# One more seven-product unit in the first down-projection block, and a finer-grained final output store

A Trainium2 kernel in Tile, reviewed for correctness before it was run.

## The reference

~~~python
import math
import jax, jax.numpy as jnp
from jax import lax
import numpy as np
D_MODEL = 2048
BATCH = 1
SEQ = 256
DEPTH = 1
MEM_LEN = 256
D_FF = 5632
POOL_GROUPS = 4
POOL_GROUP_DIM = 128
POOL_WIDTH = POOL_GROUPS * POOL_GROUP_DIM
POOL_WINDOWS = (2, 4, 8, 16)
FOX_HEADS = 16
FOX_HEAD_DIM = 64
FOX_WIDTH = FOX_HEADS * FOX_HEAD_DIM
MEM_HEADS = 4
MEM_HEAD_DIM = 128
MEM_WIDTH = MEM_HEADS * MEM_HEAD_DIM
N_BRANCHES = 3
GATE_WIDTH = N_BRANCHES * D_MODEL
Q_BLOCK = 128
EPS = 1e-6
IN_SPLITS = (POOL_WIDTH, FOX_WIDTH, FOX_WIDTH, FOX_WIDTH, FOX_HEADS, MEM_WIDTH, GATE_WIDTH)
IN_WIDTH = sum(IN_SPLITS)
kernel_name = "hybrid_pool_fox_memxattn_macaron"
def rmsnorm(x, g):
    xf = x.astype(jnp.float32)
    y = xf * lax.rsqrt(jnp.mean(xf * xf, axis=-1, keepdims=True) + EPS)
    return (y * g.astype(jnp.float32)).astype(x.dtype)
def swiglu_half_ffn(x, norm_g, w_gate_up, w_down):
    h = rmsnorm(x, norm_g)
    gate, up = jnp.split(h @ w_gate_up, 2, axis=-1)
    return 0.5 * ((jax.nn.silu(gate) * up) @ w_down)
def causal_window_mean(u, w):
    S = u.shape[1]
    cs = jnp.cumsum(u.astype(jnp.float32), axis=1)
    lagged = jnp.pad(cs, ((0, 0), (w, 0), (0, 0)))[:, :S]
    count = jnp.minimum(jnp.arange(1, S + 1), w).astype(jnp.float32)
    return ((cs - lagged) / count[None, :, None]).astype(u.dtype)
def pool_mixer(u, pool_w, pool_scale):
    B, S, _ = u.shape
    groups = u.reshape(B, S, POOL_GROUPS, POOL_GROUP_DIM)
    pooled = jnp.stack([causal_window_mean(groups[:, :, g], POOL_WINDOWS[g])
                        for g in range(POOL_GROUPS)], axis=2)
    mixed = jnp.einsum('bsgc,gcd->bsgd', pooled - groups, pool_w)
    return mixed.reshape(B, S, POOL_WIDTH) * pool_scale
def forgetting_attention(q, k, v, log_f):
    B, S, H, Dh = q.shape
    c = jnp.cumsum(log_f, axis=1).transpose(0, 2, 1)
    scale = Dh ** -0.5
    outs = []
    for i in range(S // Q_BLOCK):
        q0, q1 = i * Q_BLOCK, (i + 1) * Q_BLOCK
        logits = jnp.einsum('bqhd,bkhd->bhqk', q[:, q0:q1], k[:, :q1]).astype(jnp.float32) * scale
        logits = logits + c[:, :, q0:q1, None] - c[:, :, None, :q1]
        causal = (q0 + jnp.arange(Q_BLOCK))[:, None] >= jnp.arange(q1)[None, :]
        logits = jnp.where(causal[None, None], logits, -jnp.inf)
        p = jax.nn.softmax(logits, axis=-1).astype(v.dtype)
        outs.append(jnp.einsum('bhqk,bkhd->bqhd', p, v[:, :q1]))
    return jnp.concatenate(outs, axis=1)
def memory_attention(q, k, v):
    scale = q.shape[-1] ** -0.5
    logits = jnp.einsum('bshd,bmhd->bhsm', q, k).astype(jnp.float32) * scale
    p = jax.nn.softmax(logits, axis=-1).astype(v.dtype)
    return jnp.einsum('bhsm,bmhd->bshd', p, v)
def setup_inputs(seed: int = 0) -> dict:
    key = jax.random.key(seed)
    ks = jax.random.split(key, 24)
    nrm = lambda k, shape, fan_in: jax.random.normal(k, shape, jnp.float32) * fan_in ** -0.5
    gain = lambda k, shape: 1.0 + 0.1 * jax.random.normal(k, shape, jnp.float32)
    L = DEPTH
    return {
        "x": jax.random.normal(ks[0], (BATCH, SEQ, D_MODEL), jnp.float32),
        "mem": jax.random.normal(ks[1], (BATCH, MEM_LEN, D_MODEL), jnp.float32),
        "ffn1_norm": gain(ks[2], (L, D_MODEL)),
        "ffn1_w_gate_up": nrm(ks[3], (L, D_MODEL, 2 * D_FF), D_MODEL),
        "ffn1_w_down": nrm(ks[4], (L, D_FF, D_MODEL), D_FF),
        "mix_norm": gain(ks[5], (L, D_MODEL)),
        "mem_norm": gain(ks[6], (L, D_MODEL)),
        "w_in": nrm(ks[7], (L, D_MODEL, IN_WIDTH), D_MODEL),
        "b_forget": 2.0 + 0.1 * jax.random.normal(ks[8], (L, FOX_HEADS), jnp.float32),
        "pool_w": nrm(ks[9], (L, POOL_GROUPS, POOL_GROUP_DIM, POOL_GROUP_DIM), POOL_GROUP_DIM),
        "pool_scale": gain(ks[10], (L, POOL_WIDTH)),
        "w_pool_up": nrm(ks[11], (L, POOL_WIDTH, D_MODEL), POOL_WIDTH),
        "fox_q_norm": gain(ks[12], (L, FOX_HEAD_DIM)),
        "fox_k_norm": gain(ks[13], (L, FOX_HEAD_DIM)),
        "w_fox_o": nrm(ks[14], (L, FOX_WIDTH, D_MODEL), FOX_WIDTH),
        "w_mem_kv": nrm(ks[15], (L, D_MODEL, 2 * MEM_WIDTH), D_MODEL),
        "mem_q_norm": gain(ks[16], (L, MEM_HEAD_DIM)),
        "mem_k_norm": gain(ks[17], (L, MEM_HEAD_DIM)),
        "w_mem_o": nrm(ks[18], (L, MEM_WIDTH, D_MODEL), MEM_WIDTH),
        "w_out": nrm(ks[19], (L, D_MODEL, D_MODEL), D_MODEL),
        "ffn2_norm": gain(ks[20], (L, D_MODEL)),
        "ffn2_w_gate_up": nrm(ks[21], (L, D_MODEL, 2 * D_FF), D_MODEL),
        "ffn2_w_down": nrm(ks[22], (L, D_FF, D_MODEL), D_FF),
    }
def reference(x, mem, ffn1_norm, ffn1_w_gate_up, ffn1_w_down, mix_norm, mem_norm, w_in,
              b_forget, pool_w, pool_scale, w_pool_up, fox_q_norm, fox_k_norm, w_fox_o,
              w_mem_kv, mem_q_norm, mem_k_norm, w_mem_o, w_out,
              ffn2_norm, ffn2_w_gate_up, ffn2_w_down):
    B, S, _ = x.shape
    M = mem.shape[1]
    split_idx = list(np.cumsum(IN_SPLITS)[:-1])
    for l in range(DEPTH):
        x = x + swiglu_half_ffn(x, ffn1_norm[l], ffn1_w_gate_up[l], ffn1_w_down[l])
        h = rmsnorm(x, mix_norm[l])
        u_pool, q_f, k_f, v_f, f_logit, q_m, gate_logit = jnp.split(h @ w_in[l], split_idx, axis=-1)
        y_pool = pool_mixer(u_pool, pool_w[l], pool_scale[l]) @ w_pool_up[l]
        q_f = rmsnorm(q_f.reshape(B, S, FOX_HEADS, FOX_HEAD_DIM), fox_q_norm[l])
        k_f = rmsnorm(k_f.reshape(B, S, FOX_HEADS, FOX_HEAD_DIM), fox_k_norm[l])
        v_f = v_f.reshape(B, S, FOX_HEADS, FOX_HEAD_DIM)
        log_f = jax.nn.log_sigmoid(f_logit.astype(jnp.float32) + b_forget[l].astype(jnp.float32))
        y_fox = forgetting_attention(q_f, k_f, v_f, log_f).reshape(B, S, FOX_WIDTH) @ w_fox_o[l]
        k_m, v_m = jnp.split(rmsnorm(mem, mem_norm[l]) @ w_mem_kv[l], 2, axis=-1)
        q_m = rmsnorm(q_m.reshape(B, S, MEM_HEADS, MEM_HEAD_DIM), mem_q_norm[l])
        k_m = rmsnorm(k_m.reshape(B, M, MEM_HEADS, MEM_HEAD_DIM), mem_k_norm[l])
        v_m = v_m.reshape(B, M, MEM_HEADS, MEM_HEAD_DIM)
        y_mem = memory_attention(q_m, k_m, v_m).reshape(B, S, MEM_WIDTH) @ w_mem_o[l]
        g_pool, g_fox, g_mem = jnp.split(jax.nn.sigmoid(gate_logit), N_BRANCHES, axis=-1)
        merged = g_pool * y_pool + g_fox * y_fox + g_mem * y_mem
        x = x + merged @ w_out[l]
        x = x + swiglu_half_ffn(x, ffn2_norm[l], ffn2_w_gate_up[l], ffn2_w_down[l])
    return x
_drawn_inputs = setup_inputs
def setup_inputs(seed=0):
    import zlib
    import numpy as np
    out = dict(_drawn_inputs(seed))
    spreads = {}
    factors = {'mem_norm': 7.967,
     'b_forget': 44.968,
     'fox_q_norm': 4.115,
     'fox_k_norm': 3.579,
     'mem_q_norm': 8.0,
     'mem_k_norm': 8.0,
     'pool_scale': 5.07,
     'ffn2_norm': 5.899}
    for name, (base, spread) in spreads.items():
        noise = np.random.default_rng([zlib.crc32(name.encode()), seed]).standard_normal(out[name].shape)
        drawn = base * np.exp(spread * noise) if base else spread * noise
        out[name] = __import__('jax').numpy.asarray(drawn.astype(out[name].dtype))
    for name, factor in factors.items():
        out[name] = (out[name] * factor).astype(out[name].dtype)
    return out
~~~

## The kernel before

This version passed the check below.

~~~python
from collections import deque
from contextlib import ExitStack
import concourse.bass as bass
import concourse.tile as tile
from concourse import mybir
from concourse._compat import with_exitstack
from concourse.masks import make_identity
F32 = mybir.dt.float32
F32R = mybir.dt.float32r
I32 = mybir.dt.int32
AF = mybir.ActivationFunctionType
ALU = mybir.AluOpType
AX = mybir.AxisListType
P = 128
T = 2
S = 256
D = 2048
KD = D // P
FF = 5632
NFC = FF // 512
DOWN = (2, 5, 8, 11, 14)
EARLY = (0, 3, 1, 4, 2, 5, 6, 7)
MIXED = (3, 0, 4, 1, 5, 2, 6, 7)
KF = FF // P
EPS = 1e-6
WINDOWS = (2, 4, 8, 16)
MASKED = -1e30
MAGIC = float(0x5F3759DF)
@with_exitstack
def hybrid_layer(
    ctx: ExitStack,
    tc: tile.TileContext,
    x,
    mem,
    ffn1_norm,
    ffn1_w_gate_up,
    ffn1_w_down,
    mix_norm,
    mem_norm,
    w_in,
    b_forget,
    pool_w,
    pool_scale,
    w_pool_up,
    fox_q_norm,
    fox_k_norm,
    w_fox_o,
    w_mem_kv,
    mem_q_norm,
    mem_k_norm,
    w_mem_o,
    w_out,
    ffn2_norm,
    ffn2_w_gate_up,
    ffn2_w_down,
    out,
):
    nc = tc.nc
    PSUM = bass.MemoryType.PSUM
    cp = ctx.enter_context(tc.tile_pool(name="cp", bufs=1))
    pp = ctx.enter_context(tc.tile_pool(name="pg", bufs=30))
    wp = ctx.enter_context(tc.tile_pool(name="wp", bufs=3))
    tp = ctx.enter_context(tc.tile_pool(name="tp", bufs=8))
    st = ctx.enter_context(tc.tile_pool(name="st", bufs=2))
    mp = ctx.enter_context(tc.tile_pool(name="mp", bufs=8, space=PSUM))
    dp = ctx.enter_context(tc.tile_pool(name="dp", bufs=1, space=bass.MemoryType.DRAM))
    side = deque()
    pause = [lambda: None]
    def tick():
        if side:
            side.popleft()()
    def drain():
        while side:
            tick()
    def page(shape, dtype, name):
        return pp.tile([P, *shape], dtype, tag="p", name=name)
    def pages(n, shape, dtype, name):
        return [page(shape, dtype, name) for _ in range(n)]
    def bank(name):
        return mp.tile([P, 512], F32, tag="m", name=name)
    def temp(shape, name, dtype=F32):
        return tp.tile([P, *shape], dtype, tag="t", name=name)
    def aux(shape, name):
        return mp.tile([P, *shape], F32, tag="m", name=name)
    xv = x[0].rearrange("(t p) d -> p t d", p=P)
    xc = pages(4, [T, 512], F32, "xc")
    def load_x(c0, n):
        tc.keep_in_program_order(
            nc.sync.dma_start(out=xc[c0 // 512][:, :, c0 % 512 : c0 % 512 + n], in_=xv[:, :, c0 : c0 + n])
        )
    load_x(0, 256)
    rows0 = cp.tile([16, P], F32, name="rows0")
    nc.scalar.dma_start(out=rows0, in_=ffn1_norm[0].rearrange("(k p) -> k p", p=P))
    warm = temp([512], "warm")
    nc.gpsimd.memset(warm, 0.0)
    act = st.tile([P, 1], F32, tag="act", name="act", bufs=1)
    nc.scalar.activation(act, warm[:, :1], AF.Silu)
    pwarm = aux([512], "pwarm")
    for _ in range(2):
        nc.tensor.matmul(pwarm, warm[:, :P], warm, start=True, stop=True)
    ident = cp.tile([P, P], F32, name="ident")
    make_identity(nc, ident)
    cols0 = cp.tile([P, 16], F32, name="cols0")
    pcols0 = aux([16], "pcols0")
    nc.tensor.transpose(pcols0, rows0, ident[:16, :16])
    nc.vector.tensor_copy(cols0, pcols0)
    tri = cp.tile([P, S], F32, name="tri")
    nc.gpsimd.memset(tri, 1.0)
    nc.gpsimd.affine_select(
        out=tri, in_=tri, pattern=[[1, S]], compare_op=ALU.is_ge, fill=0.0, base=0, channel_multiplier=-1
    )
    mask = cp.tile([P, P], F32, name="mask")
    nc.gpsimd.memset(mask, 0.0)
    nc.gpsimd.affine_select(
        out=mask, in_=mask, pattern=[[-1, P]], compare_op=ALU.is_ge, fill=MASKED, base=0, channel_multiplier=1
    )
    inv = cp.tile([P, 16], F32, name="inv")
    nc.gpsimd.iota(
        inv, pattern=[[1, 16]], base=1, channel_multiplier=0, allow_small_or_imprecise_dtypes=True
    )
    cols = cp.tile([P, 56], F32, name="cols")
    bforget = cp.tile([P, 16], F32, name="bforget")
    rows = cp.tile([56, P], F32, name="rows")
    def small_loads():
        nc.vector.reciprocal(inv, inv)
        for i, g in enumerate((mix_norm, mem_norm, ffn2_norm)):
            nc.scalar.dma_start(out=rows[16 * i : 16 * i + 16, :], in_=g[0].rearrange("(k p) -> k p", p=P))
        nc.scalar.dma_start(out=rows[48:52, :], in_=pool_scale[0].rearrange("(k p) -> k p", p=P))
        for i, g in enumerate((fox_q_norm, fox_k_norm)):
            for r in range(2):
                nc.scalar.dma_start(out=rows[52 + i : 53 + i, 64 * r : 64 * r + 64], in_=g)
        for i, g in enumerate((mem_q_norm, mem_k_norm)):
            nc.scalar.dma_start(out=rows[54 + i : 55 + i, :], in_=g)
        nc.scalar.dma_start(out=bforget, in_=b_forget[0].partition_broadcast(P))
    def small_cols():
        pcols = aux([56], "pcols")
        nc.tensor.transpose(pcols, rows, ident[:56, :56])
        nc.vector.tensor_copy(cols, pcols)
    G_FFN1 = cols0
    G_MIX, G_MEM, G_FFN2 = (cols[:, 16 * i : 16 * i + 16] for i in range(3))
    G_POOL = cols[:, 48:52]
    G_FQ, G_FK, G_MQ, G_MK = (cols[:, 52 + i : 53 + i] for i in range(4))
    def rsqrt(ss, n, scale, name):
        v = st.tile([P, n], F32, tag=f"v{n}", name=name + "v")
        nc.vector.tensor_scalar(v, ss, scale, EPS, ALU.mult, ALU.add)
        y = st.tile([P, n], F32, tag=f"y{n}", name=name + "y", bufs=3)
        a = st.tile([P, n], F32, tag=f"a{n}", name=name + "a")
        ai = a.bitcast(I32)
        nc.vector.tensor_scalar(ai, v.bitcast(I32), 1, None, ALU.logical_shift_right)
        nc.vector.tensor_scalar(y.bitcast(I32), ai, -1.0, MAGIC, ALU.mult, ALU.add)
        for _ in range(3):
            nc.vector.tensor_tensor(a, y, y, ALU.mult)
            nc.vector.scalar_tensor_tensor(a, a, -0.5, v, ALU.mult, ALU.mult)
            nc.vector.scalar_tensor_tensor(y, a, 1.5, y, ALU.add, ALU.mult)
        return y
    def split(dst, j0, nj, src, gain=None):
        h, lo = dst[:, j0 : j0 + nj, 0, :], dst[:, j0 : j0 + nj, 1, :]
        if gain is None:
            nc.scalar.activation(h, src, AF.Copy)
            nc.vector.tensor_tensor(lo, src, h.bitcast(F32), ALU.subtract)
        else:
            nc.scalar.activation(h, src, AF.Copy, scale=gain)
            nc.vector.scalar_tensor_tensor(lo, src, gain, h.bitcast(F32), ALU.mult, ALU.subtract)
    def to_lhs_part(tiles, jj, src, gains, name):
        dst = page([2, 2, S], F32R, name)
        tiles.append(dst)
        ps = aux([2, S], name)
        for j in range(2):
            for t in range(T):
                k = 2 * jj + j
                nc.tensor.transpose(ps[:, j, t * P : (t + 1) * P], src(t)[:, k * P : (k + 1) * P], ident)
        if gains is None or isinstance(gains, float):
            split(dst, 0, 2, ps, gains)
        else:
            for j in range(2):
                k = 2 * jj + j
                split(dst, j, 1, ps[:, j : j + 1, :], gains[:, k : k + 1])
    def to_lhs(tiles, src, gains, name):
        return [lambda jj=jj: to_lhs_part(tiles, jj, src, gains, name) for jj in range(2)]
    def lhs_of(tiles):
        return lambda k, part, t: tiles[k // 2][:, k % 2, part, t * P : (t + 1) * P]
    def form_page(forms, tiles, j):
        xp = tiles[j]
        v, f = temp([2, S], "fv"), temp([4, P], "ff")
        nc.vector.tensor_tensor(v, xp[:, :, 0, :].bitcast(F32), xp[:, :, 1, :].bitcast(F32), ALU.add)
        a12, a22, a11, a21 = (v[:, kk, t * P : (t + 1) * P] for kk in range(2) for t in range(T))
        nc.vector.tensor_tensor(f[:, 0, :], a21, a22, ALU.subtract)
        nc.vector.tensor_tensor(f[:, 1, :], f[:, 0, :], a11, ALU.subtract)
        nc.vector.tensor_tensor(f[:, 2, :], a11, a21, ALU.subtract)
        nc.vector.tensor_tensor(f[:, 3, :], f[:, 1, :], a12, ALU.add)
        dst = page([2, 4, P], F32R, "form")
        nc.scalar.activation(dst[:, 0, :, :], f, AF.Copy)
        nc.vector.tensor_tensor(dst[:, 1, :, :], f, dst[:, 0, :, :].bitcast(F32), ALU.subtract)
        forms[j] = dst
    def parts(n):
        return (
            wp.tile([P, n], F32R, tag="wh", name="wh", bufs=5),
            wp.tile([P, n], F32R, tag="wl", name="wl", bufs=5),
        )
    def cut(dst, src):
        nc.scalar.activation(dst[0], src, AF.Copy)
        nc.vector.tensor_tensor(dst[1], src, dst[0].bitcast(F32), ALU.subtract)
    def add_product(ps, sides, wt, col, start, stop):
        for q, (part, i) in enumerate(((0, 0), (1, 0), (0, 1))):
            nc.tensor.matmul(
                ps, sides[part], wt[i][:, col : col + 512], start=start and q == 0, stop=stop and q == 2
            )
    def pair_group(w, c0, c1, lhs, forms, order, seven=None, hook=None, early=False):
        seven = list(forms) if seven is None else seven
        at = [i for i, u in enumerate(order) if u in seven]
        acc, terms = {}, {}
        def into(key, last):
            if key not in acc:
                acc[key] = bank("mm")
                return acc[key], True, last
            return acc[key], False, last
        for i, u in enumerate(order):
            end = i == len(order) - 1
            if hook:
                hook(i, u)
            raw = wp.tile([P, 2, 2, 512], F32, tag="raw", name="raw")
            for n, cc in enumerate((c0, c1)):
                nc.sync.dma_start(
                    out=raw[:, n, :, :],
                    in_=w[2 * u * P : (2 * u + 2) * P, cc : cc + 512].rearrange("(k p) c -> p k c", p=P),
                )
            if u not in seven:
                for n in range(2):
                    wt = parts(1024)
                    cut(wt, raw[:, n, :, :].rearrange("p k c -> p (k c)"))
                    for t in range(T):
                        for kk in range(2):
                            ps, start, stop = into((t, n), end and kk == 1)
                            add_product(ps, [lhs(2 * u + kk, q, t) for q in range(2)], wt, kk * 512, start, stop)
                    if not at or i > at[-1] or 1 < i < at[0] or (early and i == 0):
                        tick()
                continue
            last = i == at[-1]
            s = raw.rearrange("p n k c -> p (n k) c")
            plain = parts(1024)
            cut(plain, s[:, 0:2, :].rearrange("p s c -> p (s c)"))
            ta, tb = page([2, 512], F32, "ta"), page([2, 512], F32, "tb")
            nc.vector.tensor_tensor(ta, s[:, 3:4, :].to_broadcast([P, 2, 512]), s[:, 1:3, :], ALU.add)
            ha = (page([1024], F32R, "hah"), page([1024], F32R, "hal"))
            cut(ha, ta.rearrange("p s c -> p (s c)"))
            plain2 = parts(512)
            cut(plain2, s[:, 2, :])
            nc.vector.tensor_tensor(tb[:, 0, :], ta[:, 0, :], s[:, 2, :], ALU.add)
            nc.vector.tensor_tensor(tb[:, 1, :], tb[:, 0, :], s[:, 0, :], ALU.add)
            hb = (page([1024], F32R, "hbh"), page([1024], F32R, "hbl"))
            cut(hb, tb.rearrange("p s c -> p (s c)"))
            fm = lambda m: [forms[u][:, q, m, :] for q in range(2)]
            xq = lambda kk, t: [lhs(2 * u + kk, q, t) for q in range(2)]
            for key, sides, wt, col in (
                ("p1", xq(1, 0), plain, 512),
                ((0, 0), xq(0, 0), plain, 0),
                ("p5", fm(0), ha, 0),
                ("p7", fm(2), ha, 512),
                ((0, 1), fm(3), plain2, 0),
                ("p6", fm(1), hb, 0),
                ((1, 0), xq(0, 1), hb, 512),
            ):
                ps, start, stop = into(key, last if isinstance(key, str) else end)
                add_product(ps, sides, wt, col, start, stop)
            if last:
                a, u3, u4, v = (temp([512], n) for n in ("ua", "u3", "u4", "uv"))
                nc.scalar.activation(a, acc["p1"], AF.Copy)
                nc.vector.tensor_tensor(u3, acc["p6"], a, ALU.add)
                nc.vector.tensor_tensor(u4, acc["p5"], u3, ALU.subtract)
                nc.vector.tensor_tensor(u3, acc["p7"], u3, ALU.add)
                nc.vector.tensor_tensor(v, acc["p5"], u3, ALU.subtract)
                terms = {(0, 0): a, (1, 0): u3, (0, 1): u4, (1, 1): v}
        return acc, terms
    def mm_group(w, c0, kt, lhs, cols=((0, 512),), before=None):
        ncol = sum(n for _, n in cols)
        per, half = 2048 // ncol, 1024 // ncol
        ps = [[bank("mm") for _ in cols] for _ in range(T)]
        cuts = [0, 1, 2, 3, 4, 6, *range(8, kt + 1, per)] if before else [*range(0, kt, per), kt]
        for k0, k1 in zip(cuts, cuts[1:]):
            nk = k1 - k0
            if k0 % per == 0:
                whole = wp.tile([P, per, ncol], F32, tag="raw", name="raw")
            raw = whole[:, k0 % per : k0 % per + nk, :]
            load = nc.sync.dma_start(
                out=raw,
                in_=w[k0 * P : (k0 + nk) * P, c0 : c0 + ncol].rearrange("(k p) c -> p k c", p=P),
            )
            if before:
                tc.keep_in_program_order(load)
            if before:
                before(k0)
            for h0 in range(0, nk, half):
                nh = min(half, nk - h0)
                wh, wl = (b.rearrange("p (k c) -> p k c", c=ncol) for b in parts(half * ncol))
                rv, hv, lv = raw[:, h0 : h0 + nh, :], wh[:, :nh, :], wl[:, :nh, :]
                nc.scalar.activation(hv, rv, AF.Copy)
                nc.vector.tensor_tensor(lv, rv, hv.bitcast(F32), ALU.subtract)
                for t in range(T):
                    for kk in range(nh):
                        k = k0 + h0 + kk
                        for i, (o, n) in enumerate(cols):
                            for q, (part, wt) in enumerate(((0, wh), (0, wl), (1, wh))):
                                nc.tensor.matmul(
                                    ps[t][i][:, :n],
                                    lhs(k, part, t),
                                    wt[:, kk, o : o + n],
                                    start=k == 0 and q == 0,
                                    stop=k == kt - 1 and q == 2,
                                )
                tick()
        return ps
    def sumsq(ss, t, c, src):
        junk = temp([512], "junk")
        return nc.scalar.activation(junk, src, AF.Square, accum_out=ss[:, t, c : c + 1])
    def row_rstd(ss, name):
        r = st.tile([P, T], F32, tag="rr", name=name + "r")
        nc.vector.tensor_reduce(r, ss, axis=AX.X, op=ALU.add)
        return rsqrt(r, T, 1.0 / D, name)
    def sums(acc, terms, n):
        return [([terms[t, n]] if terms else []) + [acc[t, n]] for t in range(T)]
    class Stream:
        def __init__(self, views):
            self.views, self.cur = views, {}
        def load(self, c):
            self.cur[c] = page([T, 512], F32, "xr")
            nc.sync.dma_start(out=self.cur[c], in_=self.views[c])
        def added(self, c, ps):
            xr = self.cur.pop(c)
            for t in range(T):
                for one in ps[t]:
                    nc.vector.tensor_tensor(xr[:, t, :], one, xr[:, t, :], ALU.add)
            return xr
    def residual(old, gains, name):
        ss = st.tile([P, T, 4], F32, tag="ss", name=name + "ss")
        kept = dp.tile([4, P, T * 512], F32, name=name + "d")
        tiles, rs = [], []
        def cb(c, ps):
            xr = old.added(c, ps)
            side.extend(to_lhs(tiles, lambda t: xr[:, t, :], gains[:, 4 * c : 4 * c + 4], name))
            for t in range(T):
                sumsq(ss, t, c, xr[:, t, :])
            nc.sync.dma_start(out=kept[c], in_=xr.rearrange("p t n -> p (t n)"))
            if c == 3:
                rs.append(row_rstd(ss, name))
        return cb, tiles, rs, Stream([kept[c].rearrange("p (t n) -> p t n", t=T) for c in range(4)])
    def form_steps(forms, tiles, n=3):
        return [lambda j=j: form_page(forms, tiles, j) for j in range(n)]
    def ffn(lx, forms, rs, wgu, wd, stream, cb, before=None):
        hid, flat = [], {}
        hdram = dp.tile([NFC - 1, P, 4 * S], F32, tag="hd", name="hd", bufs=2)
        rh = st.tile([P, T], F32, tag="rh", name="rh")
        def put(c, hd):
            dst = []
            def turn(jj):
                if jj == 0:
                    dst.append(page([4, S], F32, "hf"))
                ps = aux([2, S], "hid")
                for j in range(2):
                    for t in range(T):
                        k = 2 * jj + j
                        nc.tensor.transpose(ps[:, j, t * P : (t + 1) * P], hd[t][:, k * P : (k + 1) * P], ident)
                nc.scalar.activation(dst[0][:, 2 * jj : 2 * jj + 2, :], ps, AF.Copy)
                if jj == 1:
                    nc.sync.dma_start(out=hdram[c], in_=dst[0].rearrange("p k s -> p (k s)"))
            return [lambda: turn(0), lambda: turn(1)]
        def get(c):
            if c < NFC - 1:
                flat[c] = page([4, S], F32, "hg")
                nc.sync.dma_start(out=flat[c].rearrange("p k s -> p (k s)"), in_=hdram[c])
        def use(c):
            if c < NFC - 1:
                f = flat.pop(c)
                for jj in range(2):
                    hid.append(page([2, 2, S], F32R, "hid"))
                    split(hid[-1], 0, 2, f[:, 2 * jj : 2 * jj + 2, :])
        def gated(c, gate, up):
            hd = []
            for t in range(T):
                s = gate[t]
                if c == 0:
                    s = temp([512], "sg")
                nc.scalar.activation(s, gate[t], AF.Silu, scale=rs[0][:, t : t + 1])
                h = temp([512], "hd") if c == 0 else up[t]
                nc.vector.scalar_tensor_tensor(h, up[t], rh[:, t : t + 1], s, ALU.mult, ALU.mult)
                hd.append(h)
            return hd
        pa = mm_group(wgu, 0, KD, lx, before=before)
        nc.vector.tensor_scalar(rh, rs[0], 0.5, None, ALU.mult)
        pb = mm_group(wgu, FF, KD, lx)
        hd = gated(0, [pa[t][0] for t in range(T)], [pb[t][0] for t in range(T)])
        side.extend(put(0, hd))
        for c in range(1, NFC):
            if c == NFC - 1:
                side.extend(put_last)
            acc, terms = pair_group(wgu, c * 512, FF + c * 512, lx, forms, MIXED)
            for n in range(2):
                for t in range(T):
                    d = terms[t, n]
                    nc.vector.tensor_tensor(d, acc[t, n], d, ALU.add)
            hd = gated(c, [terms[t, 0] for t in range(T)], [terms[t, 1] for t in range(T)])
            if c < NFC - 1:
                side.extend(put(c, hd))
            if c == NFC - 2:
                put_last = [lambda: get(0), lambda: get(1)]
        drain()
        use(0)
        last = to_lhs(hid, lambda t: hd[t], None, "hid")
        down = {}
        def first_block(i, u):
            if u % 2 == 0:
                c = u // 2
                if c + 2 < NFC - 1:
                    get(c + 2)
                if c + 1 < NFC - 1:
                    use(c + 1)
                elif c + 1 == NFC - 1:
                    for f in last:
                        f()
            if u + 1 in DOWN:
                form_page(down, hid, u + 1)
            if i == 17:
                stream.load(0)
                stream.load(1)
        def second_block(i, u):
            if i in (3, 5):
                form_page(down, hid, 9 if i == 3 else 12)
            if i == 17:
                stream.load(2)
                stream.load(3)
        lh = lhs_of(hid)
        ps, terms = pair_group(wd, 0, 512, lh, down, range(KF // 2), DOWN, first_block)
        side.extend(pause * 6)
        for n in range(2):
            cb(n, sums(ps, terms, n))
        rest = [u for u in range(15) if u not in DOWN]
        more = (*DOWN, 9, 12)
        rest = [u for u in rest if u not in more]
        order = [*range(16, 22), rest[0], *(u for both in zip(more, rest[1:]) for u in both), 15]
        ps, terms = pair_group(wd, 1024, 1536, lh, down, order, more, second_block)
        side.extend(pause * 2)
        for n in range(2):
            cb(2 + n, sums(ps, terms, n))
    ss0 = st.tile([P, T, 4], F32, tag="ss", name="ss0")
    tiles0, rs0 = [], []
    def prepare(c, jj):
        to_lhs_part(tiles0, jj, lambda t: xc[c][:, t, :], G_FFN1[:, 4 * c : 4 * c + 4], "x0")
    def before(k0):
        if k0 == 0:
            prepare(0, 0)
        elif k0 == 1:
            load_x(256, 256)
        elif k0 == 3:
            load_x(512, 512)
        elif k0 == 6:
            load_x(1024, 512)
        elif k0 == 8:
            load_x(1536, 512)
    def row_sums(cs):
        for c in cs:
            for t in range(T):
                tc.keep_in_program_order(sumsq(ss0, t, c, xc[c][:, t, :]))
    side.extend(pause + [lambda: prepare(0, 1)] + pause)
    for c in range(1, 4):
        side.append(lambda c=c: prepare(c, 0))
        side.append(lambda c=c: prepare(c, 1))
    side.append(lambda: row_sums(range(4)) or rs0.append(row_rstd(ss0, "x0")))
    forms0 = {}
    side.extend(form_steps(forms0, tiles0))
    side.append(small_loads)
    side.extend(pause * 3 + [small_cols])
    s0 = Stream([xv[:, :, c * 512 : (c + 1) * 512] for c in range(4)])
    cb, x1, rs, s1 = residual(s0, G_MIX, "x1")
    lx = lhs_of(x1)
    ffn(lhs_of(tiles0), forms0, rs0, ffn1_w_gate_up[0], ffn1_w_down[0], s0, cb, before=before)
    def head_norm(buf, nh, name):
        width = buf[0].shape[1]
        hd = width // nh
        hs = st.tile([P, T, nh], F32, tag=f"hs{nh}", name=name + "hs")
        for t in range(T):
            for c in range(width // 512):
                cs = slice(c * 512, (c + 1) * 512)
                n = 512 // hd
                sq = temp([n, hd], "sq")
                nc.scalar.activation(sq, buf[t][:, cs].rearrange("p (h d) -> p h d", d=hd), AF.Square)
                nc.vector.tensor_reduce(hs[:, t, c * n : (c + 1) * n], sq, axis=AX.X, op=ALU.add)
        r = rsqrt(hs.rearrange("p t h -> p (t h)"), T * nh, 1.0 / hd, name)
        for t in range(T):
            b3 = buf[t].rearrange("p (h d) -> p h d", d=hd)
            rb = r[:, t * nh : (t + 1) * nh].unsqueeze(2).to_broadcast([P, nh, hd])
            nc.vector.tensor_tensor(b3, b3, rb, ALU.mult)
    def head_T(dst, buf, gain, scale, name):
        def step(jj):
            ps = aux([2, S], name)
            for j in range(2):
                for t in range(T):
                    k = 2 * jj + j
                    nc.tensor.transpose(ps[:, j, t * P : (t + 1) * P], buf[t][:, k * P : (k + 1) * P], ident)
            o = 2 * (jj % 2)
            nc.vector.tensor_scalar(dst[jj // 2][:, o : o + 2, :], ps, gain, scale, ALU.mult, ALU.mult)
        return [lambda jj=jj: step(jj) for jj in range(2 * len(dst))]
    def project(w, c0, ncol, lhs, r, name, forms=None):
        if ncol == 512:
            both = page([T, ncol], F32, name)
            buf = [both[:, t, :] for t in range(T)]
        else:
            buf = pages(T, [ncol], F32, name)
        if forms:
            acc, terms = pair_group(w, c0, c0 + 512, lhs, forms, EARLY)
            for g in range(2):
                for t in range(T):
                    d = terms[t, g]
                    nc.vector.tensor_tensor(d, acc[t, g], d, ALU.add)
                    nc.scalar.activation(
                        buf[t][:, g * 512 : (g + 1) * 512], d, AF.Copy, scale=r[0][:, t : t + 1]
                    )
            return buf
        for g in range(ncol // 512):
            ps = mm_group(w, c0 + g * 512, KD, lhs)
            for t in range(T):
                nc.scalar.activation(
                    buf[t][:, g * 512 : (g + 1) * 512], ps[t][0], AF.Copy, scale=r[0][:, t : t + 1]
                )
        return buf
    win = w_in[0]
    mraw, mt, rm = [], [], []
    ssm = st.tile([P, T, 4], F32, tag="ss", name="ssm")
    def load_mem():
        for t in range(T):
            mraw.append(pages(2, [2, 512], F32, "mraw"))
            for i in range(2):
                nc.sync.dma_start(
                    out=mraw[t][i],
                    in_=mem[0, t * P : (t + 1) * P, i * 1024 : (i + 1) * 1024].rearrange("p (c n) -> p c n", n=512),
                )
    forms1 = {}
    side.extend(form_steps(forms1, x1))
    side.append(load_mem)
    side.extend(pause)
    for c in range(4):
        side.extend(to_lhs(mt, lambda t, c=c: mraw[t][c // 2][:, c % 2, :], G_MEM[:, 4 * c : 4 * c + 4], "memT"))
        side.append(lambda c=c: [sumsq(ssm, t, c, mraw[t][c // 2][:, c % 2, :]) for t in range(T)])
    side.append(lambda: rm.append(row_rstd(ssm, "rm")))
    qf = project(win, 512, 1024, lx, rs, "qf")
    head_norm(qf, 16, "qf")
    qT = pages(2, [4, S], F32, "qT")
    side.extend(pause * 2 + head_T(qT, qf, G_FQ, 0.125, "qT"))
    kf = project(win, 1536, 1024, lx, rs, "kf", forms1)
    drain()
    head_norm(kf, 16, "kf")
    kT = pages(2, [4, S], F32, "kT")
    side.extend(pause * 2 + head_T(kT, kf, G_FK, 1.0, "kT"))
    lm = lhs_of(mt)
    km = project(w_mem_kv[0], 0, 512, lm, rm, "km")
    head_norm(km, 4, "km")
    mkT = page([4, S], F32, "mkT")
    side.extend(pause * 4 + head_T([mkT], km, G_MK, 1.0, "mkT"))
    ps = mm_group(win, 3584, KD, lx, cols=((0, 264), (264, 264)))
    z = st.tile([P, T, 16], F32, tag="z", name="z", bufs=1)
    qm2 = page([T, 512], F32, "qm")
    qm = [qm2[:, t, :] for t in range(T)]
    for t in range(T):
        r = rs[0][:, t : t + 1]
        nc.vector.scalar_tensor_tensor(z[:, t, :], ps[t][0][:, :16], r, bforget, ALU.mult, ALU.add)
        nc.scalar.activation(qm[t][:, :248], ps[t][0][:, 16:264], AF.Copy, scale=r)
        nc.scalar.activation(qm[t][:, 248:], ps[t][1][:, :264], AF.Copy, scale=r)
    e = st.tile([P, T, 16], F32, tag="e", name="e", bufs=1)
    nc.vector.scalar_tensor_tensor(e, z, -1.0, z, ALU.mult, ALU.max)
    nc.scalar.activation(e, e, AF.Exp, scale=-1.0)
    u = st.tile([P, T, 16], F32, tag="u", name="u", bufs=1)
    lf = st.tile([P, T, 16], F32, tag="lf", name="lf", bufs=1)
    nc.vector.tensor_scalar(u, e, 1.0, None, ALU.add)
    nc.scalar.activation(lf, u, AF.Ln)
    nc.vector.scalar_tensor_tensor(e, u, -1.0, e, ALU.add, ALU.subtract)
    nc.vector.reciprocal(u, u)
    nc.vector.tensor_tensor(e, e, u, ALU.mult)
    nc.vector.tensor_tensor(e, lf, e, ALU.subtract)
    nc.vector.scalar_tensor_tensor(lf, z, 0.0, e, ALU.min, ALU.subtract)
    head_norm(qm, 4, "qm")
    cd = dp.tile([16, S], F32, name="cd")
    cq = st.tile([P, T, 16], F32, tag="cq", name="cq", bufs=1)
    cb2 = []
    def cumulate():
        pc = aux([S], "pc")
        nc.tensor.matmul(pc[:16, :P], lf[:, 0, :], tri[:, :P], start=True, stop=True)
        nc.tensor.matmul(pc[:16, P:], lf[:, 0, :], tri[:, P:], start=True, stop=False)
        nc.tensor.matmul(pc[:16, P:], lf[:, 1, :], tri[:, :P], start=False, stop=True)
        ncT = st.tile([16, S], F32, tag="ncT", name="ncT", bufs=1)
        nc.vector.tensor_scalar(ncT, pc[:16, :], -1.0, None, ALU.mult)
        nc.sync.dma_start(out=cd, in_=ncT)
        pq = aux([T, 16], "pq")
        nc.tensor.matmul(pq[:, 0, :], tri[:, :P], lf[:, 0, :], start=True, stop=True)
        nc.tensor.matmul(pq[:, 1, :], tri[:, P:], lf[:, 0, :], start=True, stop=False)
        nc.tensor.matmul(pq[:, 1, :], tri[:, :P], lf[:, 1, :], start=False, stop=True)
        nc.vector.tensor_copy(cq, pq)
    def spread():
        for i in range(4):
            cb2.append(page([4, S], F32, "cb"))
            nc.sync.dma_start(out=cb2[i], in_=cd[4 * i : 4 * i + 4, :].partition_broadcast(P))
    mqT = page([4, S], F32, "mqT")
    side.extend(pause * 2 + [cumulate])
    side.extend(head_T([mqT], qm, G_MQ, 1.0, "mqT"))
    side.append(spread)
    vm = project(w_mem_kv[0], 512, 512, lm, rm, "vm")
    drain()
    def staged(n, steps, gap):
        first, *rest = steps
        side.append(lambda: first(0))
        side.extend(pause)
        for i in range(n):
            if i + 1 < n:
                side.append(lambda i=i: first(i + 1))
            for f in rest:
                side.append(lambda f=f, i=i: f(i))
            side.extend(pause * gap)
    ym = pages(2, [2, 2, S], F32R, "ym")
    msc = 128.0**-0.5
    mpr, mpt = {}, {}
    def mem_logits(h):
        lg = aux([T, S], "mlg")
        for t in range(T):
            nc.tensor.matmul(lg[:, t, :], mqT[:, h, t * P : (t + 1) * P], mkT[:, h, :], start=True, stop=True)
        nm = st.tile([P, T], F32, tag="nm", name="nm")
        nc.vector.tensor_reduce(nm, lg, axis=AX.X, op=ALU.max, negate=True)
        nc.vector.tensor_scalar(nm, nm, msc, None, ALU.mult)
        rsum = st.tile([P, T], F32, tag="rsum", name="rsum")
        pr = mpr[h] = temp([T, S], "mpr")
        for t in range(T):
            nc.scalar.activation(
                pr[:, t, :], lg[:, t, :], AF.Exp, bias=nm[:, t : t + 1], scale=msc, accum_out=rsum[:, t : t + 1]
            )
        nc.vector.reciprocal(rsum, rsum)
        for t in range(T):
            nc.vector.tensor_scalar(pr[:, t, :], pr[:, t, :], rsum[:, t : t + 1], None, ALU.mult)
    def mem_turn(h):
        pr = mpr.pop(h)
        pt = aux([T, S], "mpt")
        for m in range(2):
            for t in range(T):
                nc.tensor.transpose(pt[:, m, t * P : (t + 1) * P], pr[:, t, m * P : (m + 1) * P], ident)
        mpt[h] = temp([T, S], "mptc")
        nc.scalar.copy(mpt[h], pt)
    def mem_values(h):
        ptc = mpt.pop(h)
        av = aux([S], "mav")
        for m in range(2):
            nc.tensor.matmul(av, vm[m][:, h * P : (h + 1) * P], ptc[:, m, :], start=m == 0, stop=m == 1)
        split(ym[h // 2], h % 2, 1, av.unsqueeze(1))
    side.extend(pause)
    staged(4, (mem_logits, mem_turn, mem_values), 0)
    ps = mm_group(win, 0, KD, lx)
    yp = pages(2, [2, 2, S], F32R, "yp")
    poolw = temp([4, P], "poolw")
    nc.sync.dma_start(out=poolw, in_=pool_w[0].rearrange("g c d -> c g d"))
    uf = []
    for t in range(T):
        u = temp([512], "uf")
        nc.scalar.activation(u, ps[t][0], AF.Copy, scale=rs[0][:, t : t + 1])
        uf.append(u)
    pooled = {}
    def pool_window(g):
        w = WINDOWS[g]
        pu = aux([S], "pu")
        for t in range(T):
            nc.tensor.transpose(pu[:, t * P : (t + 1) * P], uf[t][:, g * P : (g + 1) * P], ident)
        ua, sa, sb = (temp([16 + S], "pool") for _ in range(3))
        for b in (ua, sa, sb):
            nc.gpsimd.memset(b[:, :16], 0.0)
        nc.scalar.copy(ua[:, 16:], pu)
        cur, nxt, step = ua, sa, 1
        while step < w:
            nc.vector.tensor_tensor(nxt[:, 16:], cur[:, 16:], cur[:, 16 - step : 16 + S - step], ALU.add)
            cur, nxt = nxt, (sb if nxt is sa else sa)
            step *= 2
        nc.vector.scalar_tensor_tensor(
            nxt[:, 16 + w :], cur[:, 16 + w :], 1.0 / w, ua[:, 16 + w :], ALU.mult, ALU.subtract
        )
        nc.vector.tensor_tensor(nxt[:, 16 : 16 + w], cur[:, 16 : 16 + w], inv[:, :w], ALU.mult)
        nc.vector.tensor_tensor(nxt[:, 16 : 16 + w], nxt[:, 16 : 16 + w], ua[:, 16 : 16 + w], ALU.subtract)
        pooled[g] = nxt
    def pool_mix(g):
        pm = aux([S], "pm")
        nc.tensor.matmul(pm, poolw[:, g, :], pooled.pop(g)[:, 16:], start=True, stop=True)
        split(yp[g // 2], g % 2, 1, pm.unsqueeze(1), G_POOL[:, g : g + 1])
    side.append(lambda: pool_window(0))
    for g in range(4):
        if g < 3:
            side.append(lambda g=g: pool_window(g + 1))
        else:
            side.extend(pause)
        side.append(lambda g=g: pool_mix(g))
    vf = project(win, 2560, 1024, lx, rs, "vf")
    drain()
    yf = pages(4, [2, 2, S], F32R, "yf")
    fpr, fpt = {}, {}
    def fox_logits(pair):
        fpr[pair] = []
        lgs = [aux([3 * P], "flg") for _ in range(2)]
        halves = [(lg, slice(64 * i, 64 * i + 64)) for i, lg in enumerate(lgs)]
        for lg, hs in halves:
            nc.tensor.matmul(lg[:, :P], qT[pair // 4][hs, pair % 4, :P], kT[pair // 4][hs, pair % 4, :P], start=True, stop=True)
        for lg, hs in halves:
            nc.tensor.matmul(lg[:, P:], qT[pair // 4][hs, pair % 4, P:], kT[pair // 4][hs, pair % 4, :], start=True, stop=True)
        for i, lg in enumerate(lgs):
            h = 2 * pair + i
            ck = cb2[h // 4][:, h % 4, :]
            pr = temp([3 * P], "fpr")
            nc.vector.scalar_tensor_tensor(pr[:, :P], lg[:, :P], cq[:, 0, h : h + 1], ck[:, :P], ALU.add, ALU.add)
            nc.vector.scalar_tensor_tensor(pr[:, P:], lg[:, P:], cq[:, 1, h : h + 1], ck, ALU.add, ALU.add)
            diag = pr.rearrange("p (b k) -> p b k", k=P)[:, 0:3:2, :]
            nc.vector.tensor_tensor(diag, diag, mask.unsqueeze(1).to_broadcast([P, 2, P]), ALU.add)
            nm = st.tile([P, T], F32, tag="nm", name="nm")
            rsum = st.tile([P, T], F32, tag="rsum", name="rsum")
            parts = (pr[:, :P], pr[:, P:])
            for t in range(T):
                nc.vector.tensor_reduce(nm[:, t : t + 1], parts[t], axis=AX.X, op=ALU.max, negate=True)
            for t in range(T):
                nc.scalar.activation(
                    parts[t], parts[t], AF.Exp, bias=nm[:, t : t + 1], accum_out=rsum[:, t : t + 1]
                )
            nc.vector.reciprocal(rsum, rsum)
            for t in range(T):
                nc.vector.tensor_scalar(parts[t], parts[t], rsum[:, t : t + 1], None, ALU.mult)
            fpr[pair].append(pr)
    def fox_turn(pair):
        fpt[pair] = []
        for pr in fpr.pop(pair):
            pt = aux([3 * P], "fpt")
            for i in range(3):
                nc.tensor.transpose(pt[:, i * P : (i + 1) * P], pr[:, i * P : (i + 1) * P], ident)
            ptc = temp([3 * P], "fptc")
            nc.scalar.copy(ptc, pt)
            fpt[pair].append(ptc)
    def fox_values(pair):
        av = aux([S], "fav")
        for i, ptc in enumerate(fpt.pop(pair)):
            h = 2 * pair + i
            hs, vs = slice(64 * i, 64 * i + 64), slice(h * 64, h * 64 + 64)
            nc.tensor.matmul(av[hs, :P], vf[0][:, vs], ptc[:, :P], start=True, stop=True)
            nc.tensor.matmul(av[hs, P:], vf[0][:, vs], ptc[:, P : 2 * P], start=True, stop=False)
            nc.tensor.matmul(av[hs, P:], vf[1][:, vs], ptc[:, 2 * P :], start=False, stop=True)
        split(yf[pair // 2], pair % 2, 1, av.unsqueeze(1))
    staged(8, (fox_logits, fox_turn, fox_values), 0)
    acc = pages(4, [T, 512], F32, "acc")
    mg, formsg, forms2 = [], {}, {}
    branches = (
        (w_pool_up[0], 4, lhs_of(yp), 0),
        (w_mem_o[0], 4, lhs_of(ym), 2 * D),
        (w_fox_o[0], 8, lhs_of(yf), D),
    )
    for i, (w, kt, ly, off) in enumerate(branches):
        if i > 0:
            drain()
        for c0 in range(0, 4, 2):
            gates = {}
            def sigmoid(c, src):
                gates[c] = []
                for t in range(T):
                    g = src[t] if i > 0 else temp([512], "gate")
                    nc.scalar.activation(g, src[t], AF.Sigmoid, scale=rs[0][:, t : t + 1])
                    gates[c].append(g)
            def merge(c):
                py = mm_group(w, c * 512, kt, ly)
                for t in range(T):
                    a, g = acc[c][:, t, :], gates[c][t]
                    if i == 0:
                        nc.vector.tensor_tensor(a, py[t][0], g, ALU.mult)
                    else:
                        nc.vector.tensor_tensor(g, py[t][0], g, ALU.mult)
                        nc.vector.tensor_tensor(a, a, g, ALU.add)
                if i == 2:
                    side.extend(to_lhs(mg, lambda t, c=c: acc[c][:, t, :], None, "mg"))
            if i > 0:
                o = 4112 + off + c0 * 512
                pg, terms = pair_group(win, o, o + 512, lx, forms1, MIXED)
                for n in range(2):
                    for t in range(T):
                        d = terms[t, n]
                        nc.vector.tensor_tensor(d, pg[t, n], d, ALU.add)
                for n in range(2):
                    sigmoid(c0 + n, [terms[t, n] for t in range(T)])
                for n in range(2):
                    merge(c0 + n)
                if i == 2 and c0 == 0:
                    side.extend(form_steps(formsg, mg))
            else:
                for c in (c0, c0 + 1):
                    pg = mm_group(win, 4112 + off + c * 512, KD, lx)
                    sigmoid(c, [pg[t][0] for t in range(T)])
                    merge(c)
    cb, x2, rs, s2 = residual(s1, G_FFN2, "x2")
    lg = lhs_of(mg)
    for c in (0, 2):
        for n in range(2):
            s1.load(c + n)
        po, terms = pair_group(w_out[0], c * 512, c * 512 + 512, lg, formsg, MIXED, early=c == 0)
        if c == 2:
            side.extend(pause * 2)
        for n in range(2):
            cb(c + n, sums(po, terms, n))
    side.extend(form_steps(forms2, x2))
    def store(c, ps):
        o = s2.added(c, ps)
        for t in range(T):
            nc.sync.dma_start(out=out[0, t * P : (t + 1) * P, c * 512 : (c + 1) * 512], in_=o[:, t, :])
    ffn(lhs_of(x2), forms2, rs, ffn2_w_gate_up[0], ffn2_w_down[0], s2, store)
_INS = [
    "x", "mem", "ffn1_norm", "ffn1_w_gate_up", "ffn1_w_down", "mix_norm", "mem_norm", "w_in", "b_forget",
    "pool_w", "pool_scale", "w_pool_up", "fox_q_norm", "fox_k_norm", "w_fox_o", "w_mem_kv", "mem_q_norm",
    "mem_k_norm", "w_mem_o", "w_out", "ffn2_norm", "ffn2_w_gate_up", "ffn2_w_down",
]
_OUTS = [((1, 256, 2048), "float32")]
def kernel(**inputs):
    import numpy as _np
    import concourse.bacc as _bacc
    import concourse.tile as _tile
    from concourse import mybir as _mybir
    from concourse.bass_utils import run_bass_kernel_spmd as _run
    nc = _bacc.Bacc("TRN2", target_bir_lowering=False, num_devices=1)
    arrays, args = {}, []
    for name in _INS:
        a = _np.ascontiguousarray(inputs[name])
        arrays[f"in_{name}_dram"] = a
        args.append(nc.dram_tensor(f"in_{name}_dram", a.shape, _mybir.dt.from_np(a.dtype), kind="ExternalInput").ap())
    for i, (shape, dtype) in enumerate(_OUTS):
        dt = _mybir.dt.from_np(_np.dtype(dtype))
        args.append(nc.dram_tensor(f"out_{i}_dram", shape, dt, kind="ExternalOutput").ap())
    with _tile.TileContext(nc, schedule_with_timeline_sim=True) as tc:
        hybrid_layer(tc, *args)
    r = _run(nc, [arrays], core_ids=[0])
    got = tuple(r.results[0][f"out_{i}_dram"] for i in range(len(_OUTS)))
    return got[0]
~~~

## The change

The feed-forward down-projection computes two 512-column blocks at once and replaces eight products by seven on selected pairs of contraction tiles. The change adds unit 17 to that set for the first block only, through a new tuple `FIRST`, to remove more TensorE work; the second block keeps its own list. The final store now issues each output DMA as soon as its row half has been added, and cuts the very last piece into two 256-column halves, so that the tail after the last matmul is shorter.

~~~diff
--- before.py
+++ after.py
@@ -18,8 +18,9 @@
 KD = D // P
 FF = 5632
 NFC = FF // 512
 DOWN = (2, 5, 8, 11, 14)
+FIRST = (2, 5, 8, 11, 14, 17)
 EARLY = (0, 3, 1, 4, 2, 5, 6, 7)
 MIXED = (3, 0, 4, 1, 5, 2, 6, 7)
 KF = FF // P
 EPS = 1e-6
@@ -323,13 +324,17 @@
             self.views, self.cur = views, {}
         def load(self, c):
             self.cur[c] = page([T, 512], F32, "xr")
             nc.sync.dma_start(out=self.cur[c], in_=self.views[c])
-        def added(self, c, ps):
+        def added(self, c, ps, done=None):
             xr = self.cur.pop(c)
             for t in range(T):
                 for one in ps[t]:
-                    nc.vector.tensor_tensor(xr[:, t, :], one, xr[:, t, :], ALU.add)
+                    cuts = (0, 256, 512) if done and c == 3 and t == T - 1 and one is ps[t][-1] else (0, 512)
+                    for a, b in zip(cuts, cuts[1:]):
+                        nc.vector.tensor_tensor(xr[:, t, a:b], one[:, a:b], xr[:, t, a:b], ALU.add)
+                        if done and one is ps[t][-1]:
+                            done(xr, t, a, b)
             return xr
     def residual(old, gains, name):
         ss = st.tile([P, T, 4], F32, tag="ss", name=name + "ss")
         kept = dp.tile([4, P, T * 512], F32, name=name + "d")
@@ -415,9 +420,9 @@
                     use(c + 1)
                 elif c + 1 == NFC - 1:
                     for f in last:
                         f()
-            if u + 1 in DOWN:
+            if u + 1 in FIRST:
                 form_page(down, hid, u + 1)
             if i == 17:
                 stream.load(0)
                 stream.load(1)
@@ -427,9 +432,9 @@
             if i == 17:
                 stream.load(2)
                 stream.load(3)
         lh = lhs_of(hid)
-        ps, terms = pair_group(wd, 0, 512, lh, down, range(KF // 2), DOWN, first_block)
+        ps, terms = pair_group(wd, 0, 512, lh, down, range(KF // 2), FIRST, first_block)
         side.extend(pause * 6)
         for n in range(2):
             cb(n, sums(ps, terms, n))
         rest = [u for u in range(15) if u not in DOWN]
@@ -798,11 +803,13 @@
         for n in range(2):
             cb(c + n, sums(po, terms, n))
     side.extend(form_steps(forms2, x2))
     def store(c, ps):
-        o = s2.added(c, ps)
-        for t in range(T):
-            nc.sync.dma_start(out=out[0, t * P : (t + 1) * P, c * 512 : (c + 1) * 512], in_=o[:, t, :])
+        def done(xr, t, a, b):
+            nc.sync.dma_start(
+                out=out[0, t * P : (t + 1) * P, c * 512 + a : c * 512 + b], in_=xr[:, t, a:b]
+            )
+        s2.added(c, ps, done)
     ffn(lhs_of(x2), forms2, rs, ffn2_w_gate_up[0], ffn2_w_down[0], s2, store)
 _INS = [
     "x", "mem", "ffn1_norm", "ffn1_w_gate_up", "ffn1_w_down", "mix_norm", "mem_norm", "w_in", "b_forget",
     "pool_w", "pool_scale", "w_pool_up", "fox_q_norm", "fox_k_norm", "w_fox_o", "w_mem_kv", "mem_q_norm",
~~~

## The check

The check is the build for the chip, then a run in the instruction-level simulator with its race detector on. The run must end, and the outputs must be finite and agree with the reference within bounds. The ways it can end:

A. it passes
B. a data race: two accesses to the same memory (SBUF, PSUM or DRAM) that nothing orders, a PSUM bank conflict among them
C. a semaphore race: a wait that different increments can meet, or an increment or clear that is not ordered with a wait and can change what the wait sees
D. deadlock or hang: instructions wait on each other for ever, whether the build finds the cycle, the simulator stops, or the run times out
E. NaN or inf turns up in an output or on the way
F. wrong values: finite, but they differ from the reference by more than the check allows
G. a read of memory that was never written or still holds another tile's data, or an access out of bounds
H. the build refuses the kernel: no space, an operand or instruction that the hardware rules do not allow, or a check of the builder such as low-precision accumulation
I. the chip stops the program with an error

## The review, before the run

The output path is the smaller risk. `added` calls `done` only when `one is ps[t][-1]`, after both the term and the bank have been added. The DMA reads `xr[:, t, a:b]`, exactly the slice just written, and Tile orders the two. The cuts (0, 256, 512) cover the row half once. `residual` passes no `done` and keeps its old behaviour.

PSUM: `pair_group` holds four `(t, n)` banks plus p1, p5, p6, p7, which is all eight. The next `aux` is in `last`, the `to_lhs` steps at u = 18. With `FIRST` the four product banks are drained in the `if last:` branch at u = 17, one unit earlier, so a bank is free. The start/stop flags follow `at[-1]`, which is now 17.

Temps: tag "t" has 8 slots. The last `hd` pair (2) and `ua, u3, u4, uv` (4) make 6, and `form_page`'s two are gone by then. This fits.

Indices: at u = 16 the hook runs `use(9)` and then `form_page(down, hid, 17)`. `hid` then has 20 entries, so `hid[17]` exists. The second block uses `more = (*DOWN, 9, 12)`, so it treats unit 17 as plain and needs no form for it. The algebra is the same as for the other units, so rounding barely changes.

The place that deserves least trust is the page pool: `pp`, tag "p", `bufs=30`, 4 KiB per slot. Pages live at u = 17 of the first block:
- `hid`: chunk 0 comes from `use(0)`, and `use(c + 1)` runs at each even u. After u = 16 chunks 0..9 exist, two pages each: 20. The second block reads every unit, so none is released.
- Forms: 2, 5, 8, 11 and 14 are read again through `more`, and 17 is about to be read: 6.
- Flat pages: `get(9)` ran at u = 14 and was consumed at u = 16: 0.
- The hook at `if i == 17:` still runs `stream.load(0)` and `stream.load(1)` before the body of unit 17. These `xr` pages stay until `cb` after the block: 2.

That is 28 slots held, with 2 left. Unit 17 is now in `seven`, so it needs `ta`, `tb` and the two pairs `ha` and `hb`.

First writes go `ta` (29), then `hah` (30), then `hal`. `cut(ha, ...)` computes `hal` from `ta` and `hah`, so all three must be live at once. `hal` needs a 31st slot.

Nothing can give one back:
- `ta` is still to be read by the `hal` subtraction and by the `tb` add.
- `hah` waits for p5 and p7, which also need `hal`.
- Form 17 waits for matmuls of this same unit, some of which need `ha` or `hb`.
- The `xr` pages wait for the sums after the block, which need unit 17's products.
- The `hid` pages and the other forms wait for the second block.

Reordering does not help. Tiles of one tag take their first writes in code order, so `xr` cannot be pushed behind `ta`. The wait is circular, and the build should report it.

The old version stays within the pool:
- At u = 14: 18 `hid` + 5 forms + 1 flat + 6 temporaries = 30.
- At u = 17 the unit was plain and took no pages beyond 20 + 5 + 2 = 27.
- At u = 18: 22 + 5 + 2 = 29.
- At the second block's first seven-product unit: 15 `hid` + 7 forms + 4 new `x1` pages = 26, leaving 4 where 3 are the strict minimum.

So the pool was already near its limit. The change adds a form and six temporaries exactly where the residual prefetch lands, and neither `bufs=30` nor the `i == 17` prefetch moved. `ffn` runs twice, and the first call already meets this.

Chances: A 9%, B 1%, C 1%, D 84%, E 0.5%, F 1%, G 1%, H 2%, I 0.5%.

Forecast: D.

## The result

The version deadlocked.

~~~text
DeadlockException: Deadlock detected!
Tile hal_4873 (needed by I-4875, InstTensorTensor from kernel.py::203) is waiting for a slot of tag 'p' of pool 'pg' (bufs=30); all of that tag's slots are held by form_4129, form_4274, form_4407, form_4548, form_4681, form_4820, hah_4872, hid_4069, hid_4072, hid_4077, hid_4080, hid_4169, hid_4172, hid_4261, hid_4264, hid_4359, hid_4362, hid_4447, hid_4450, hid_4535, hid_4538, hid_4633, hid_4636, hid_4721, hid_4724, hid_4807, hid_4810, ta_4869, xr_4858, xr_4860.
Tile hid_4925 (needed by I-4926, InstMatmult from kernel.py::172) is waiting for a slot of tag 'm' of pool 'mp' (bufs=8); all of that tag's slots are held by hid_4917, mm_4090, mm_4097, mm_4108, mm_4115, mm_4206, mm_4210, mm_4217.
Tile raw_5129 (needed by I-5130, InstDMACopy from kernel.py::224) is waiting for a slot of tag 'raw' (without tag= or offset=, a tile's tag is its name) of pool 'wp' (bufs=3); all of that tag's slots are held by raw_4862, raw_5037, raw_5090.
Tile wh_5056 (needed by I-5058, InstActivation from kernel.py::202) is waiting for a slot of tag 'wh' (without tag= or offset=, a tile's tag is its name) of pool 'wp' (bufs=5); all of that tag's slots are held by wh_4935, wh_4970, wh_5005, wh_5021, wh_5040.
If the tiles on a line above must be live at the same time, raise bufs= for their tag or give some of them another tag.
  line 834, in kernel: with _tile.TileContext(nc, schedule_with_timeline_sim=True) as tc:
~~~

## The repair

A later version passed the same check. Against the failing version:

~~~diff
--- before.py
+++ after.py
@@ -19,7 +19,7 @@
 FF = 5632
 NFC = FF // 512
 DOWN = (2, 5, 8, 11, 14)
-FIRST = (2, 5, 8, 11, 14, 17)
+FOUR = (0, 4, 1, 5, 2, 6, 3, 7)
 EARLY = (0, 3, 1, 4, 2, 5, 6, 7)
 MIXED = (3, 0, 4, 1, 5, 2, 6, 7)
 KF = FF // P
@@ -421,7 +421,7 @@
                 elif c + 1 == NFC - 1:
                     for f in last:
                         f()
-            if u + 1 in FIRST:
+            if u + 1 in DOWN:
                 form_page(down, hid, u + 1)
             if i == 17:
                 stream.load(0)
@@ -433,7 +433,7 @@
                 stream.load(2)
                 stream.load(3)
         lh = lhs_of(hid)
-        ps, terms = pair_group(wd, 0, 512, lh, down, range(KF // 2), FIRST, first_block)
+        ps, terms = pair_group(wd, 0, 512, lh, down, range(KF // 2), DOWN, first_block)
         side.extend(pause * 6)
         for n in range(2):
             cb(n, sums(ps, terms, n))
@@ -548,17 +548,16 @@
     qf = project(win, 512, 1024, lx, rs, "qf")
     head_norm(qf, 16, "qf")
     qT = pages(2, [4, S], F32, "qT")
-    side.extend(pause * 2 + head_T(qT, qf, G_FQ, 0.125, "qT"))
+    side.extend(pause * 6 + head_T(qT, qf, G_FQ, 0.125, "qT"))
     kf = project(win, 1536, 1024, lx, rs, "kf", forms1)
-    drain()
     head_norm(kf, 16, "kf")
     kT = pages(2, [4, S], F32, "kT")
-    side.extend(pause * 2 + head_T(kT, kf, G_FK, 1.0, "kT"))
+    side.extend(pause + head_T(kT, kf, G_FK, 1.0, "kT"))
     lm = lhs_of(mt)
     km = project(w_mem_kv[0], 0, 512, lm, rm, "km")
     head_norm(km, 4, "km")
     mkT = page([4, S], F32, "mkT")
-    side.extend(pause * 4 + head_T([mkT], km, G_MK, 1.0, "mkT"))
+    side.extend(pause * 3 + head_T([mkT], km, G_MK, 1.0, "mkT"))
     ps = mm_group(win, 3584, KD, lx, cols=((0, 264), (264, 264)))
     z = st.tile([P, T, 16], F32, tag="z", name="z", bufs=1)
     qm2 = page([T, 512], F32, "qm")
@@ -755,6 +754,8 @@
     for i, (w, kt, ly, off) in enumerate(branches):
         if i > 0:
             drain()
+        else:
+            side.append(lambda: form_page(forms1, x1, 3))
         for c0 in range(0, 4, 2):
             gates = {}
             def sigmoid(c, src):
@@ -776,7 +777,9 @@
                     side.extend(to_lhs(mg, lambda t, c=c: acc[c][:, t, :], None, "mg"))
             if i > 0:
                 o = 4112 + off + c0 * 512
-                pg, terms = pair_group(win, o, o + 512, lx, forms1, MIXED)
+                pg, terms = pair_group(
+                    win, o, o + 512, lx, forms1, FOUR if i == 1 else MIXED, range(4 if i == 1 else 3)
+                )
                 for n in range(2):
                     for t in range(T):
                         d = terms[t, n]
~~~

## Which parts matter

Each of these was run through the same check:

- only the part of the repair at lines 436 to 436 (from `ps, terms = pair_group(wd, 0, 512, lh, down, range(KF // 2), FIRST, fi`) of the failing version: passed the check
- only the part of the repair at lines 551 to 556 (from `side.extend(pause * 2 + head_T(qT, qf, G_FQ, 0.125, "qT"))`) of the failing version: deadlocked, as before
- only the part of the repair at lines 561 to 561 (from `side.extend(pause * 4 + head_T([mkT], km, G_MK, 1.0, "mkT"))`) of the failing version: deadlocked, as before

## Why

The fault is unit 17 becoming a seven-product unit in the first down-projection block: `pair_group(wd, 0, 512, lh, down, range(KF // 2), FIRST, first_block)`. Such a unit takes six pages of tag `p` (`ta`, `tb` and the pairs `ha`, `hb`). The pool has 30 slots: `tc.tile_pool(name="pg", bufs=30)`.

In code order, these pages come first and are still live at unit 17:
- 20 `hid` pages. `use(0)` and the calls at even units up to 16 give ten chunks of two. The second block reads them all, so none is free.
- 6 forms. Those for 2, 5, 8, 11 and 14 are read again in the second block. The form for 17 is built in the hook at unit 16 and read by unit 17's own products.
- 2 `xr` pages, `stream.load(0)` and `stream.load(1)`, issued by the hook at `if i == 17:` just before the unit's body. They are read in `cb` after the block.

That is 28. The unit's body then writes `ta` (29) and `hah` (30). The next tile of the tag in code order is `hal`, written by the subtraction in `cut`. The tool's list has exactly this make-up: six forms, twenty `hid`, two `xr`, `ta_4869`, `hah_4872`, with `hal_4873` waiting.

Every holder precedes the waiter in code, and every holder's last reader is the waiting subtraction itself or comes later. That instruction reads `ta` and `hah`. The p5 and p7 products need `hal`. The sums that read `xr` need unit 17's products. The second block, which reads the `hid` pages and the other five forms, gets no bank: seven of the eight stay with the first block, and the last with a transpose queued behind `hal`. So `hal` waits for slots whose release waits for `hal`.

The other lines of the message follow from the first:
- **Banks.** At the first seven-product unit, each `add_product` makes three instructions and each new bank takes one number. Counting back from `mm_4217` makes it p6, `mm_4210` p7 and `mm_4206` p5. p1 is not held: its products need only `plain`, and `nc.scalar.activation(a, acc["p1"], AF.Copy)` could empty it. A transpose bank, `hid_4917`, is held instead. Its `split` needs a `p` page that queues behind `hal`.
- **`raw` and `wh`.** Later units load ahead and then stall behind the unfinished (1, 0) sum or the missing `hid` pages.

The line of the repair that decides is the one at 436, `FIRST` back to `DOWN` in `pair_group`. Alone it passed, with the hook still building the form for 17. Unit 17 is then plain and takes no `ta`, `tb`, `ha` or `hb`. This removes the demand, so it is a real cure, though it gives up the extra seven-product unit.

The lines at 551 to 556 and at 561 each deadlocked as before and have nothing to do with it. The hook's change back to `DOWN` only drops a form nobody reads; the run of line 436 alone shows it is not needed. The `FOUR` tuple and the extra form for the mixer gates concern another phase; on their own they were not run. The finer output store is untouched by the repair and passes with it.

The tool suggests a larger `bufs`. Thirty pages of 4 KiB, three `raw` of 8 KiB, ten `wh`/`wl` of 4 KiB and eight temps of 2 KiB already make 200 KiB. A 31st page leaves 4 KiB of the roughly 208 KiB that the Trainium skill's "SBUF — State Buffer" gives as usable. The tiles of `cp` alone take about 3.4 KiB and `ncT` another 1 KiB, so it probably does not fit (not run).

Loading `xr` after unit 17 would free two slots (not run). The evidence does not settle whether that suffices.

## On a chip

No harm on a chip can follow, since the build raises the exception on leaving the `TileContext` and no program is produced. This rests on the tool message, whose last line points at that `with` statement.

## The review in hindsight

The review was right, in the letter and in the tile. The deciding step was the count of live pages at unit 17, namely 20 `hid`, 6 forms, 0 flat and 2 `xr`, followed by the first writes in code order: "`ta` (29), then `hah` (30), then `hal`". The tool's list of holders matches it item by item.

It then closed each way out by naming the reader every holder waits for, and it ruled out reordering through the rule on first writes. The comparison with the old version, where unit 17 was plain and 27 pages were held at it, showed why the same pool had passed before.

The review also cleared the output store, the PSUM banks and the temps. The repair keeps the output store unchanged and passes. The bank line in the message is a consequence of the missing page, not a separate shortage.

## What to carry to other kernels

When a change moves one more unit of work onto a path that needs extra tiles, count the live slots of each tag at that very trip, together with any prefetch issued on the same trip. Count up to the largest set that must be live at once, and ask for each holder whether its last reader depends on the tile that waits, directly or through work that cannot run before it. A reader that merely comes later in the code does not count, since the scheduler may run it early. If every holder does depend on the waiting tile, the build deadlocks whatever order the scheduler picks. Later lines of a deadlock message may only be work queued behind the first wait.
